# A change to a kernel

A Trainium2 kernel in raw Bass. Each change is traced through the code before it is run; then its result is given, and at the end why.

## The inputs

From the reference program:

~~~python
D_MODEL = 1024
BATCH = 1
SEQ = 128
DEPTH = 2
DEC_BATCH = 1
DEC_SEQ = 128
PAST_LEN = 128
GRID_W = 64
H_M = 4
DH_M = 128
H_R = 4
DH_R = 128
W_M = H_M * DH_M
W_R = H_R * DH_R
N_GATES = 4 * H_M
D_IN = 4 * W_M + N_GATES + 4 * W_R
SPLITS = [W_M, 2 * W_M, 3 * W_M, 4 * W_M, 4 * W_M + N_GATES,
          4 * W_M + N_GATES + W_R, 4 * W_M + N_GATES + 2 * W_R, 4 * W_M + N_GATES + 3 * W_R]
CHUNK = 128
D_FF = 2816
N_EXPERTS = 8
TOP_K = 2
N_DENSE = (DEPTH + 1) // 2
N_MOE = DEPTH // 2
ROPE_BASE = 10000.0
EPS = 1e-6
kernel_name = 'hybrid_mlstm_retention_diffusion_step'
~~~

The reference program's inputs, by name, type and shape:

~~~text
x_prompt: float32 [1, 128, 1024]
x_sample: float32 [1, 128, 1024]
state_mlstm_C: float32 [1, 2, 2, 4, 128, 128]
state_mlstm_n: float32 [1, 2, 2, 4, 128]
state_mlstm_m: float32 [1, 2, 2, 4]
state_ret_S: float32 [1, 2, 2, 4, 128, 128]
c: float32 [1, 1024]
c_ctx: float32 [1024]
norm1_g: float32 [2, 1024]
norm2_g: float32 [2, 1024]
norm_f_g: float32 [1024]
w_ada: float32 [2, 1024, 6144]
b_ada: float32 [2, 6144]
w_in: float32 [2, 1024, 4112]
b_gates: float32 [2, 16]
ret_decay_logit: float32 [2, 2, 4]
mlstm_norm_g: float32 [2, 512]
ret_norm_g: float32 [2, 512]
w_out: float32 [2, 1024, 1024]
ffn_w_gate: float32 [1, 1024, 2816]
ffn_w_up: float32 [1, 1024, 2816]
ffn_w_down: float32 [1, 2816, 1024]
moe_w_router: float32 [1, 1024, 8]
moe_w_gate: float32 [1, 8, 1024, 2816]
moe_w_up: float32 [1, 8, 1024, 2816]
moe_w_down: float32 [1, 8, 2816, 1024]
~~~

## The kernel

This version passes the check below. Parts that the changes do not touch are left out, as marked.

~~~python
from contextlib import ExitStack
import numpy as np
import concourse.bass as bass
from concourse import mybir
ALU = mybir.AluOpType
ACT = mybir.ActivationFunctionType
F32 = mybir.dt.float32
F32R = mybir.dt.float32r
BF16 = mybir.dt.bfloat16
I32 = mybir.dt.int32
U32 = mybir.dt.uint32
AX_X = mybir.AxisListType.X
P = 128
S = 2
D = 1024
KT = D // P
DEPTH = 2
H = 4
WH = H * P
GATES = 4 * H
# ... lines 21 to 25 left out
NE = 8
# ... lines 27 to 29 left out
BLK = 512
HALF = 1024
RAW = 8
# ... lines 33 to 71 left out
class Stages:
    def __init__(self, sem, first, layer, last):
        self.sem = sem
        self.value = {(n, None): k + 1 for k, n in enumerate(first)}
        for l in range(DEPTH):
            base = len(self.value)
            self.value |= {(n, l): base + k + 1 for k, n in enumerate(layer(l))}
        base = len(self.value)
        self.value |= {(n, None): base + k + 1 for k, n in enumerate(last)}
        self.at = 0
    def done(self, ins, name, l=None):
        self.at += 1
        assert self.value[(name, l)] == self.at, (name, l, self.at)
        ins.then_inc(self.sem, 1)
    def wait(self, eng, name, l=None):
        eng.wait_ge(self.sem, self.value[(name, l)])
# ... lines 88 to 90 left out
ADA_NB = 4
ADA_W = S * ADA_NB
ADA_FILL = {("first", 0): 32,
# ... lines 94 to 103 left out
def static_units():
    left = [("ada", l, b, h, []) for l in range(DEPTH) for b in range(6 * D // BLK) for h in range(2)]
    units = []
    def ada(l, *steps):
        tiles = sum(ADA_FILL.get((step, l), 0) for step in steps)
# ... lines 109 to 125 left out
def bass_hybrid_backbone(nc, a, o):
    ctx = ExitStack()
    with ctx:
        base = 16512
        def at(name, offset, shape, dt=F32):
            return nc.alloc_sbuf_tensor_at(name, shape, dt, offset=base + offset)
        def sem(name):
            return ctx.enter_context(nc.semaphore(name))
        raw = [at(f"raw{n}", 8192 * n, [P, 2 * HALF]) for n in range(RAW)]
        top = 8192 * RAW
# ... lines 136 to 168 left out
        nath = at("nath", m, [P, S, D], F32R)
        natl = at("natl", m + 8192, [P, S, D], F32R)
        m += 16384
        yh = at("yh", m, [P, D], F32R)
        yl = at("yl", m + 4096, [P, D], F32R)
# ... lines 174 to 187 left out
        top = region + region_size
        x = at("x", top, [P, S, D])
        top += 8192
        XTh = [at("XTh0", top, [P, KT, P], F32R), at("XTh1", top + 8192, [P, KT, P], F32R)]
        XTl = [at("XTl0", top + 4096, [P, KT, P], F32R), at("XTl1", top + 12288, [P, KT, P], F32R)]
        hi4, lo4 = at("hi4", top + 8192, [P, HALF], F32R), at("lo4", top + 12288, [P, HALF], F32R)
        top += 16384
        N1 = at("N1", top, [P, S, D])
        N2 = at("N2", top + 8192, [P, S, KT, P])
# ... lines 197 to 201 left out
        small_at = [top]
# ... lines 203 to 210 left out
        modc = [small(f"modc{l}", [P, 48, S]) for l in range(DEPTH)]
# ... lines 212 to 215 left out
        adarow = small("adarow", [ADA_W, BLK])
        scol = small("scol", [P, KT, S])
        bg = small("bg", [P, DEPTH, GATES])
        retl = small("retl", [P, DEPTH, 2 * H])
# ... lines 220 to 222 left out
        m0b = small("m0b", [P, DEPTH, 2, H])
        m0r = small("m0r", [2 * H, DEPTH, 2])
        wr = small("wr", [P, KT, NE])
# ... lines 226 to 234 left out
        em = small("em", [P, 2, S, H])
        wi = small("wi", [P, 2, H])
# ... lines 237 to 246 left out
        ss = small("ss", [P, S, 8])
        ln_v = small("ln_v", [P, S, 8])
        rs = small("rs", [P, S, 8])
        rs2 = small("rs2", [P, S, 8])
# ... lines 251 to 260 left out
        stmp = small("stmp", [P, S, NE])
        keys = small("keys", [P, 2, S])
# ... lines 263 to 268 stand in the diff
        trib = cst[:, C_TRIB:C_TRIB + P]
        ones = cst[:, C_ONES:C_ONES + P]
        iota = cst[:, C_IOTA:C_IOTA + P]
        pb = ctx.enter_context(nc.psum_tensor("pb", [P, 8, BLK], F32))
        def bank(n):
            return pb[:, n, :]
        def tiles(n):
            return pb[:, n, :].rearrange("p (t c) -> p t c", c=P)
# ... lines 277 to 282 stand in the diff
        ffn_silu, ffn_prod = sem("ffn_silu"), sem("ffn_prod")
        ffn_tr, ffn_hTh, ffn_hTl = (sem(n) for n in ("ffn_tr", "ffn_hTh", "ffn_hTl"))
        job_silu, job_prod = sem("job_silu"), sem("job_prod")
        job_tr, job_hTh, job_hTl = (sem(n) for n in ("job_tr", "job_hTh", "job_hTl"))
        sel_ready, ptr_mm, pt_ready = sem("sel_ready"), sem("ptr_mm"), sem("pt_ready")
        sel_step, key_step = sem("sel_step"), sem("key_step")
        gath_mm, xh_ready, xl_ready = sem("gath_mm"), sem("xh_ready"), sem("xl_ready")
        yh_ready, yl_ready, scat_mm, acc_done = sem("yh_ready"), sem("yl_ready"), sem("scat_mm"), sem("acc_done")
# ... lines 291 to 311 stand in the diff
        for n, u in enumerate(units):
            for k, size in enumerate(u[-1]):
                halves.append((n, k * HALF, size))
        halves_before = [sum(len(u[-1]) for u in units[:n]) for n in range(len(units) + 1)]
        def through(kind, l, b):
            return halves_before[1 + max(n for n, u in enumerate(units) if u[:3] == (kind, l, b))]
        ffn_first = halves_before[min(n for n, u in enumerate(units) if u[0] == "ffn")]
# ... lines 319 to 343 left out
        def _(sp):
            loads = [
# ... lines 346 to 350 left out
                (rowsB[32:48, :], a["norm2_g"].rearrange("l (r p) -> (l r) p", p=P)),
# ... lines 352 to 372 stand in the diff
                else:
                    sp.wait_ge(lo_done, halves_before[n + 1])
            for n, unit in enumerate(units):
# ... lines 376 to 378 left out
                cols = {"gates": GATES, "ffn": (BLK if b < 20 else F - 5 * BLK) if b < 22 else D}.get(kind, BLK)
                sp.dma_start(unit_view(raw[n % RAW], sum(sizes) or 2 * HALF, cols), source(unit))\
                    .then_inc(raw_ld[n % RAW], 16)
                if kind == "gates":
                    if l > 0:
                        pe_st.wait(sp, "o1", l - 1)
                        dve_st.wait(sp, "x2", l - 1)
# ... lines 386 to 389 left out
            def job(u, e):
                src = ffn_source(*(a[f"moe_w_{w}"][0][e] if isinstance(e, int) else
# ... lines 392 to 395 left out
                sp.dma_start(unit_view(raw[slot], 2 * HALF, cols), src).then_inc(moe_ld[slot], 16)
            for u in range(UNITS_FFN):
                if u < RAW:
                    wait_used(max(n for n in range(len(units)) if n % RAW == u))
                else:
                    sp.wait_ge(lo_done, n_static_halves + 2 * (last_user(RAW_MOE_SLOT, u) + 1))
                job(u, 0)
            dve_st.wait(sp, "route", 1)
            jobs = sp.value_load(jti[0:1, MAX_JOBS:MAX_JOBS + 1], min_val=NE, max_val=NE + 3)
            with sp.Fori(1, jobs) as i:
                e = sp.value_load(jti[0:1, bass.ds(i, 1)], min_val=0, max_val=NE - 1)
                for u in range(UNITS_FFN):
                    sp.wait_ge(lo_done, i * HALVES_FFN + (n_static_halves + 2 * (last_user(RAW_MOE_SLOT, u) + 1)))
                    job(u, e)
            pe_st.wait(sp, "gb2", 1)
            sp.dma_start(gfin[:, :], a["norm_f_g"].rearrange("(o n) -> o n", o=1).to_broadcast([P, D]))\
                .then_inc(gfin_ld, 16)
            dve_st.wait(sp, "yf")
            sp.dma_start(o["y_prompt"][0], yfin[:, 0, :]).then_inc(y_out, 16)
            sp.dma_start(o["y_sample"][0], yfin[:, 1, :]).then_inc(y_out, 16)
            sp.wait_ge(y_out, 32)
            sp.wait_ge(st_out, 16 * 8)
            sp.wait_ge(m_out, 16 * 4)
# ... lines 419 to 424 stand in the diff
                pool.dma_start(o["new_m"][0, l, 1:2, :], mrow[0:1, 1, 0, :]).then_inc(m_out, 16)
# ... lines 426 to 436 left out
        def _(act):
            chain = [0]
            pos = [0]
            def link(ins):
                chain[0] += 1
                ins.then_inc(act_chain, 1)
                act.wait_ge(act_chain, chain[0])
            def copy(out, in_, scale=1.0):
                return nc.scalar.activation(out, in_, ACT.Copy, scale=scale)
            def split(n=1):
                for _ in range(n):
                    q = pos[0]
                    u, off, size = halves[q]
                    if off == 0:
                        act.wait_ge(raw_ld[u % RAW], 16 * (u // RAW + 1))
                    if q >= HLS:
                        act.wait_ge(w_used, q - HLS + 1)
                    copy(hi[q % HLS][:, 0:size], raw[u % RAW][:, off:off + size]).then_inc(hi_done, 1)
                    pos[0] += 1
# ... lines 456 to 470 stand in the diff
                for s, step in enumerate((name + "a", name)):
                    pe_st.wait(act, step, l)
                    for k in range(2):
                        ins = copy(dst(s, k), tiles(4 + k))
                    act_st.done(ins, step, l)
            def ffn_act(split_half, pace, ns, i, first, silu, hTh, sems):
# ... lines 477 to 486 left out
                def do_hT(j):
                    nt = 4 if j < 5 else 2
                    for s in range(ns):
                        act.wait_ge(tr, i * (6 * ns) + (ns * j + s + 1))
                        copy(hTh[:, 4 * j:4 * j + nt, s, :], tiles(4 + s)[:, 0:nt, :]).then_inc(hTh_sem, 1)
                for h in range(HALVES_FFN):
# ... lines 493 to 495 left out
                            do_silu(j)
# ... lines 497 to 502 stand in the diff
            link(nc.scalar.activation(rtmp[:, :, :], rtmp[:, :, :], ACT.Exp))
# ... lines 504 to 525 stand in the diff
                def block_out(b):
                    act.wait_ge(w_used, through("in", l, b))
# ... lines 528 to 535 stand in the diff
                for h in range(H):
                    nc.scalar.activation(DS[:, h, :], cst[:, C_RELP:C_RELP + P], ACT.Exp,
                                         scale=rlg[:, l, h:h + 1])
                    ins = nc.scalar.activation(TR[:, h, :], cst[:, C_RELM:C_RELM + P], ACT.Exp,
                                               scale=rlg[:, l, H + h:H + h + 1])
                act_st.done(ins, "dse", l)
                dve_st.wait(act, "mc", l)
                act_st.done(nc.scalar.activation(em[:, :, :, :], mrow[:, :, :, :], ACT.Exp, scale=-1.0), "em", l)
                act_st.done(nc.scalar.activation(wi[:, :, :], dm[:, :, :], ACT.Exp), "wi", l)
# ... lines 545 to 548 left out
                for s in range(S):
# ... lines 550 to 554 left out
                    for d in range(2):
                        for h in range(H):
                            ins = nc.scalar.activation(ET[:, d, h, :], tiles(d)[:, h, :], ACT.Exp,
                                                       bias=Ac[:, d, s, h:h + 1])
# ... lines 559 to 574 left out
                ada_rows_out(3 * l + 1)
                gate_rows("gb1", l)
                dve_st.wait(act, "hv", l)
                rsqrt(ss[:, :, :], 8, "hrs", l)
                pe_st.wait(act, "yt", l)
                for s in range(S):
                    for t in range(KT):
                        g = 48 + 4 * l + t if t < H else 56 + 4 * l + t - H
# ... lines 583 to 595 stand in the diff
            pe_st.wait(act, "nat", 1)
            for s in range(S):
                for k in range(2):
                    ins = copy(nath[:, s, k * BLK:(k + 1) * BLK], bank(2 * s + k))
            act_st.done(ins, "nath", 1)
            dve_st.wait(act, "top", 1)
            act_st.done(nc.scalar.activation(wts[:, 1, :], wts[:, 0, :], ACT.Exp), "we", 1)
            def gather_hi(n):
                act.wait_ge(gath_mm, n + 1)
                for k in range(2):
                    copy(XTh[0][:, 4 * k:4 * k + 4, :], tiles(6 + k)).then_inc(xh_ready, 1)
            def y_hi(n):
                act.wait_ge(w_used, n * HALVES_FFN + n_static_halves)
                act.wait_ge(pt_ready, n)
                for c in range(2):
                    copy(yh[:, c * BLK:(c + 1) * BLK], bank(2 + c), gs[:, 0:1]).then_inc(yh_ready, 1)
            gather_hi(0)
            dve_st.wait(act, "route", 1)
            jobs = act.value_load(jti[0:1, MAX_JOBS:MAX_JOBS + 1], min_val=NE, max_val=NE + 3)
            with act.Fori(0, jobs) as i:
                def split_job(h):
# ... lines 617 to 622 left out
                    copy(hi[h % HLS_MOE][:, :],
# ... lines 624 to 626 left out
                    if h == GATHER_AFTER + PACE_JOB[0]:
                        gather_hi(i + 1)
# ... lines 629 to 636 stand in the diff
        def _(dve):
            chain = [0]
            pos = [0]
            v = nc.vector
            def link(ins):
                chain[0] += 1
                ins.then_inc(dve_chain, 1)
                dve.wait_ge(dve_chain, chain[0])
            def split(n=1):
                for _ in range(n):
                    q = pos[0]
                    u, off, size = halves[q]
                    dve.wait_ge(hi_done, q + 1)
# ... lines 650 to 661 stand in the diff
                return v.scalar_tensor_tensor(out=out, in0=z, scalar=0.0, in1=softplus, op0=ALU.min,
                                              op1=ALU.subtract)
            def mean(n, width, name, l=None):
                dve_st.done(v.tensor_scalar(ss[:, :, 0:n], ss[:, :, 0:n], 1.0 / width, EPS, ALU.mult, ALU.add),
                            name, l)
            def modulation(batch):
                dve.wait_ge(ada_turned, batch + 1)
                l, b = batch // 3, batch % 3 * ADA_NB
                bias = colsA[:, 48 * l + 4 * b:48 * l + 4 * (b + ADA_NB)]
                v.tensor_tensor(
                    modc[l][:, 4 * b:4 * (b + ADA_NB), :].rearrange("p (b t) s -> p b t s", t=4),
                    bank(7)[:, 0:4 * ADA_W].rearrange("p (t b s) -> p b t s", t=4, s=S),
                    bias.rearrange("p (b t o) -> p b t o", t=4, o=1).to_broadcast([P, ADA_NB, 4, S]), ALU.add)\
                    .then_inc(ada_cols, 1)
            def norm(k, l):
# ... lines 677 to 686 stand in the diff
                g0 = (16 if k == 1 else 32) + 8 * l
                comp = 1 if k == 1 else 4
                dve_st.done(v.scalar_tensor_tensor(
                    out=scol[:, :, :], in0=modc[l][:, 8 * comp:8 * comp + 8, :], scalar=1.0,
# ... lines 691 to 716 stand in the diff
                lag, t_after = pace
                def do_prod(j):
# ... lines 719 to 726 left out
                def do_hT(j):
                    nt = 4 if j < 5 else 2
                    for s in range(ns):
                        dve.wait_ge(hTh_sem, i * (6 * ns) + (ns * j + s + 1))
                        v.tensor_tensor(hTl[:, 4 * j:4 * j + nt, s, :], tiles(4 + s)[:, 0:nt, :],
                                        hTh[:, 4 * j:4 * j + nt, s, :].bitcast(F32), ALU.subtract)\
                            .then_inc(hTl_sem, 1)
                for h in range(HALVES_FFN):
                    split_half(h)
                    for j in range(6):
                        if h == UP_END[j] + lag:
                            do_prod(j)
# ... lines 739 to 745 stand in the diff
            dve_st.done(v.memset(m0r[:, :, :], 0.0), "prep")
            pe_st.wait(dve, "cols")
            v.tensor_copy(colsA[:, :], bank(4)[:, 0:96])
            act_st.wait(dve, "csil")
            v.tensor_copy(colsB[:, :], bank(5)[:, 0:80])
# ... lines 751 to 756 stand in the diff
            for d in range(4):
                ins = v.tensor_scalar(dqk[:, :, d, :], rlg[:, :, d % 2 * H:(d % 2 + 1) * H],
                                      cst[:, C_POS + d:C_POS + d + 1], None, ALU.mult)
# ... lines 760 to 766 stand in the diff
                dve_st.done(negative_abs(nab[:, :, :], gt[:, :, 2 * H:4 * H]), "gates", l)
                def by_direction(t):
                    return t.rearrange("p s (d h) -> p d s h", d=2)
                def block_out(b):
                    dve.wait_ge(w_used, through("in", l, b))
# ... lines 772 to 779 stand in the diff
                        act_st.wait(dve, "gate_e", l)
                        for d in range(2):
                            ins = log_sigmoid(FL[:, d, :, :], gt[:, :, (2 + d) * H:(3 + d) * H],
                                              lp[:, :, d * H:(d + 1) * H])
                        dve_st.done(ins, "fl", l)
                    if b == 2:
                        pe_st.wait(dve, "bcum", l)
                        link(v.tensor_copy(Bc[:, :, :, :],
                                           bank(5)[:, 0:16].rearrange("p (d s h) -> p d s h", d=2, s=S)))
                        for d in range(2):
                            ins = v.tensor_tensor(Ac[:, d, :, :], gt[:, :, d * H:(d + 1) * H], Bc[:, d, :, :],
                                                  ALU.subtract)
# ... lines 792 to 798 stand in the diff
                                             ALU.max, ALU.max)
                        link(v.tensor_tensor_scan(MR[:, 1, ::-1], AR[:, 1, ::-1], AR[:, 1, ::-1],
                                                  m0r[:, l, 1:2], ALU.max, ALU.max))
                        dve_st.done(v.tensor_scalar(nMR[:, :, :], MR[:, :, :], -1.0, None, ALU.mult), "mr", l)
                    if b == 6:
                        pe_st.wait(dve, "mcol", l)
# ... lines 805 to 815 left out
                x1, x2 = qk[:, :, :, 0, :], qk[:, :, :, 1, :]
# ... lines 817 to 824 left out
                dve_st.done(v.tensor_tensor(x2, x2, rope2[:, :, :, :], ALU.add), "rope", l)
                dve_st.wait(dve, "rope", l)
                act_st.wait(dve, "dse", l)
# ... lines 828 to 832 left out
                for s in range(S):
# ... lines 834 to 849 left out
                    act_st.wait(dve, "wi", l)
# ... lines 851 to 907 left out
                dve_st.wait(dve, "yr1", l)
# ... lines 909 to 912 left out
                act_st.wait(dve, "hrs", l)
                act_st.wait(dve, "sig", l)
# ... lines 915 to 922 left out
                pe_st.wait(dve, "yt", l)
                act_st.wait(dve, "yh", l)
# ... lines 925 to 932 left out
                split(8)
                act_st.wait(dve, "gb1", l)
                residual([(s, c, 2 * c + s) for c in range(2) for s in range(S)],
                         lambda s, c: through("out", l, c), "x1", l)
                norm(2, l)
                if l == 0:
                    ffn_dve(lambda h: split(1), PACE_DENSE, S, 0, ffn_first, silu_d, act_d, hTh_d, hTl_d,
                            (ffn_silu, ffn_prod, ffn_tr, ffn_hTh, ffn_hTl))
# ... lines 941 to 946 stand in the diff
                for k in range(2):
                    c = slice(k * BLK, (k + 1) * BLK)
                    ins = v.tensor_tensor(natl[:, s, c], bank(2 * s + k), nath[:, s, c].bitcast(F32), ALU.subtract)
            dve_st.done(ins, "natl", 1)
# ... lines 951 to 958 left out
            dve_st.wait(dve, "top", 1)
# ... lines 960 to 964 left out
            dve_st.done(v.tensor_tensor(MK[:, :, :], M1[:, :, :], M2[:, :, :], ALU.add), "masks", 1)
            act_st.wait(dve, "we", 1)
# ... lines 967 to 989 left out
            dve_st.done(v.tensor_copy(jti[:, :], jtf[:, :]), "route", 1)
# ... lines 991 to 995 left out
            def select_sum():
                v.tensor_tensor(Pr[:, :, :], P1[:, :, :], P2[:, :, :], ALU.add).then_inc(sel_ready, 1)
# ... lines 998 to 1012 left out
            def accumulate(n, s):
                for c in range(2):
                    dve.wait_ge(scat_mm, n * 4 + (2 * s + c + 1))
                    v.tensor_tensor(N1[:, s, c * BLK:(c + 1) * BLK], bank(6 + c),
                                    N1[:, s, c * BLK:(c + 1) * BLK], ALU.add).then_inc(acc_done, 1)
# ... lines 1018 to 1021 left out
            dve_st.wait(dve, "route", 1)
            jobs = dve.value_load(jti[0:1, MAX_JOBS:MAX_JOBS + 1], min_val=NE, max_val=NE + 3)
            with dve.Fori(0, jobs) as i:
                def split_job(h):
# ... lines 1026 to 1028 left out
                    v.tensor_tensor(lo[q][:, :], raw[RAW_MOE_SLOT[u]][:, h % 2 * HALF:(h % 2 + 1) * HALF],
                                    hi[q][:, :].bitcast(F32), ALU.subtract).then_inc(lo_done, 1)
# ... lines 1031 to 1047 left out
            y_lo(jobs)
            accumulate(jobs, 0)
# ... lines 1050 to 1058 stand in the diff
            refine(1)
            dve.wait_ge(gfin_ld, 16)
            for s in range(S):
                ins = v.scalar_tensor_tensor(out=yfin[:, s, :], in0=x[:, s, :], scalar=rs[:, s, 0:1],
                                             in1=gfin[:, :], op0=ALU.mult, op1=ALU.mult)
            dve_st.done(ins, "yf")
        @block.tensor
        def _(pe):
# ... lines 1067 to 1079 left out
            def gate_rows(name, l, comp):
                for s, step in enumerate((name + "a", name)):
                    if s:
                        act_st.wait(pe, name + "a", l)
                    for t in range(KT):
                        ins = mm(tiles(4 + t // 4)[:, t % 4, :],
                                 modc[l][:, 8 * comp + t, s:s + 1].to_broadcast([P, P]), ident,
# ... lines 1087 to 1097 stand in the diff
                def turns(j):
                    nt = 4 if j < 5 else 2
                    for s in range(ns):
# ... lines 1101 to 1103 left out
                        for t in range(nt):
                            ins = turn(tiles(4 + s)[:, t, :], act_t[:, s, t * P:(t + 1) * P])
                        ins.then_inc(tr, 1)
                for h in range(HALVES_FFN):
# ... lines 1108 to 1135 left out
                        if h == t_after[j]:
                            turns(j)
# ... lines 1138 to 1144 stand in the diff
            ada_at = [0]
            ada_unit = [n for n, u in enumerate(units) if u[0] == "ada"]
            def fill(step, l):
                for _ in range(ADA_FILL.get((step, l), 0)):
                    k, kt = divmod(ada_at[0], KT)
                    batch, j = divmod(k, ADA_NB)
                    u = ada_unit[2 * k + kt // 4]
                    if batch and j == kt == 0:
                        pe.wait_ge(ada_cols, batch)
# ... lines 1154 to 1159 left out
                    if kt % 4 == 3:
                        ins.then_inc(ada_sum, 1)
                    ada_at[0] += 1
            def ada_turns(batch):
                pe.wait_ge(ada_rows, batch + 1)
                for t in range(4):
                    ins = turn(bank(7)[:, t * ADA_W:(t + 1) * ADA_W], adarow[:, t * P:(t + 1) * P], ADA_W)
                ins.then_inc(ada_turned, 1)
            fill("first", 0)
            for l in range(DEPTH):
                if l:
                    dve_st.wait(pe, "x2", l - 1)
# ... lines 1172 to 1180 stand in the diff
                release(ins)
                for b in range(8):
# ... lines 1183 to 1194 left out
                    if b == 1:
                        dve_st.wait(pe, "fl", l)
# ... lines 1197 to 1199 left out
                    if b == 3:
                        dve_st.wait(pe, "ba", l)
# ... lines 1202 to 1205 left out
                    if b == 5:
                        dve_st.wait(pe, "mr", l)
# ... lines 1208 to 1226 left out
                for s in range(S):
# ... lines 1228 to 1230 left out
                    dve_st.wait(pe, "mc", l)
# ... lines 1232 to 1278 left out
                    else:
                        dve_st.wait(pe, "y1", l)
                        dve_st.wait(pe, "rope", l)
# ... lines 1282 to 1303 left out
                dve_st.wait(pe, "yr1", l)
# ... lines 1305 to 1307 left out
                dve_st.wait(pe, "yn", l)
# ... lines 1309 to 1313 left out
                dve_st.wait(pe, "yl", l)
# ... lines 1315 to 1327 left out
                if l == 0:
                    pe.wait_ge(ada_cols, 3 * l + 3)
                    gate_rows("gb2", l, 5)
                    fill("gb2", l)
                    dve_st.wait(pe, "xl2", l)
                    act_st.wait(pe, "gb2", l)
# ... lines 1334 to 1337 left out
                            fill(f"ffn{h // 2}", l)
# ... lines 1339 to 1345 stand in the diff
                             start=(kt == 0), stop=(kt == KT - 1))
            pe_st.done(ins, "router", 1)
            for s in range(S):
                for t in range(KT):
                    ins = turn(tiles(2 * s + t // 4)[:, t % 4, :], N2[:, s, t, :])
            pe_st.done(ins, "nat", 1)
            dve_st.wait(pe, "masks", 1)
# ... lines 1353 to 1365 left out
            def scatter(n, s):
                pe.wait_ge(yl_ready, n * 2 + 2)
                for c in range(2):
# ... lines 1369 to 1372 left out
                    mm(bank(6 + c), PT[:, s, :], yl[:, cols], start=False, stop=True).then_inc(scat_mm, 1)
            dve_st.wait(pe, "natl", 1)
            gather(0)
            dve_st.wait(pe, "route", 1)
# ... lines 1377 to 1422 left out
~~~

## The check

Each version is built for the chip and then run in the instruction-level simulator with its race detector on. The run must end, and the outputs must be finite and agree with the reference within bounds. A version can fail by a data race, a semaphore race, a deadlock, NaN or inf, wrong values, a read of memory that it has not written, or a refusal by the build. The simulator fills memory that was never written with NaN and refuses most reads of bytes that still belong to an earlier tile.

## Change 1, to the kernel above

~~~diff
--- before.py
+++ after.py
@@ -263,6 +263,7 @@
         wts = small("wts", [P, 2, S])
         jti = small("jti", [1, MAX_JOBS + 1], I32)
         gs = small("gs", [P, 1])
+        print("LEFT", 229368-base-small_at[0])
         assert base + small_at[0] <= 229368, base + small_at[0]
         ident = cst[:, C_ID:C_ID + P]
         trif = cst[:, C_TRIF:C_TRIF + P]
@@ -277,6 +278,7 @@
         raw_ld = [sem(f"raw_ld{n}") for n in range(RAW)]
         moe_ld = [sem(f"moe_ld{n}") for n in range(RAW)]
         hi_done, lo_done, w_used = sem("hi_done"), sem("lo_done"), sem("w_used")
+        cond_ld, m0r_ld = sem("cond_ld"), sem("m0r_ld")
         small_ld, state_ld, gfin_ld = sem("small_ld"), sem("state_ld"), sem("gfin_ld")
         ada_sum, ada_rows, ada_turned, ada_cols = (sem(f"ada_{n}") for n in ("sum", "rows", "turned", "cols"))
         in_evA, in_evD = sem("in_evA"), sem("in_evD")
@@ -291,21 +293,21 @@
         dve_chain, act_chain = sem("dve_chain"), sem("act_chain")
         st_out, m_out, n_out, y_out = sem("st_out"), sem("m_out"), sem("n_out"), sem("y_out")
         pe_st = Stages(sem("pe_stage"), ["cols"], lambda l: [
-            "xt1", "bcum", "arow", "mcol",
+            "xt1a", "xt1", "bcum", "arow", "mcol",
             "qk0", "mb0", "pqk0", "num0", "cst", "nst", "nrow", "qkr0", "pr0", "o0", "rst",
-            "qk1", "mb1", "pqk1", "num1", "qkr1", "pr1", "o1", "gb1a", "gb1", "yt", "xt2",
+            "qk1", "mb1", "pqk1", "num1", "qkr1", "pr1", "o1", "gb1a", "gb1", "yt", "xt2a", "xt2",
             *(["gb2a", "gb2"] if l == 0 else ["router", "nat", "rank", "gb2a", "gb2"])], [])
         act_st = Stages(sem("act_stage"), ["csil", "rlp", "rdec"], lambda l: [
-            "sq1", "rs1", "xh1", "gate_e", "dse", "em", "wi", "sig",
+            "sq1", "rs1", "xn1", "h1", "xh1a", "xh1", "gate_e", "dse", "em", "wi", "sig",
             "kt0", "et0", "stc", "ktr0", "rstc",
-            "kt1", "et1", "ktr1", "gb1a", "gb1", "hrs", "yh", "sq2", "rs2",
-            *(["xh2", "gb2a", "gb2"] if l == 0 else ["nath", "we", "gb2a", "gb2"])], ["sqf", "rsf"])
+            "kt1", "et1", "ktr1", "gb1a", "gb1", "hrs", "yh", "sq2", "rs2", "xn2", "h2",
+            *(["xh2a", "xh2", "gb2a", "gb2"] if l == 0 else ["nath", "we", "gb2a", "gb2"])], ["sqf", "rsf"])
         dve_st = Stages(sem("dve_stage"), ["prep", "cond", "rnab", "rarg"], lambda l: [
-            "v1", "xn1", "mod1", "h1", "xl1", "gates", "fl", "ba", "mr", "mc", "rope",
+            "v1", "rf1", "xn1", "mod1", "h1a", "xl1a", "xl1", "gates", "fl", "ba", "mr", "mc", "rope",
             "qt0", "st0", "vw", "y0", "nc", "nr", "qtr0", "str0", "vwr", "yr0",
-            "qt1", "st1", "y1", "qtr1", "str1", "yr1", "hv", "yn", "yl", "x1",
-            "v2", "xn2", "mod2", "h2",
-            *(["xl2", "x2"] if l == 0 else ["natl", "top", "masks", "route", "x2"])], ["vf", "yf"])
+            "qt1", "st1", "y1", "qtr1", "str1", "yr1", "hv", "yn", "yl", "x1a", "x1",
+            "v2", "rf2", "xn2", "mod2", "h2a",
+            *(["xl2a", "xl2", "x2a", "x2"] if l == 0 else ["natl", "top", "masks", "route", "x2a", "x2"])], ["vf", "yf"])
         units = static_units()
         n_static_halves = sum(len(u[-1]) for u in units)
         halves = []
@@ -352,21 +354,9 @@
                 (rowsB[48:56, :], a["mlstm_norm_g"].rearrange("l (r p) -> (l r) p", p=P)),
                 (rowsB[56:64, :], a["ret_norm_g"].rearrange("l (r p) -> (l r) p", p=P)),
                 (rowsB[64:80, :], a["state_mlstm_n"].rearrange("b l d h p -> (b l d h) p")),
-                (x[:, 0, :], a["x_prompt"][0]),
-                (x[:, 1, :], a["x_sample"][0]),
-                (bg[:, :, :], a["b_gates"].rearrange("(o l) g -> o l g", o=1).to_broadcast([P, DEPTH, GATES])),
-                (retl[:, :, :], a["ret_decay_logit"].rearrange("(o l) d h -> o l (d h)", o=1)
-                    .to_broadcast([P, DEPTH, 2 * H])),
-                (m0b[:, :, :, :], a["state_mlstm_m"].to_broadcast([P, DEPTH, 2, H])),
-                (wr[:, :, :], a["moe_w_router"][0].rearrange("(k p) e -> p k e", p=P)),
             ]
             for dst, src in loads:
-                sp.dma_start(dst, src).then_inc(small_ld, 16)
-            dve_st.wait(sp, "prep")
-            for l in range(DEPTH):
-                for d in range(2):
-                    sp.dma_start(m0r[H:2 * H, l, d:d + 1], a["state_mlstm_m"][0, l, d].rearrange("(h o) -> h o", o=1))\
-                        .then_inc(small_ld, 16)
+                sp.dma_start(dst, src).then_inc(cond_ld, 16)
             def wait_used(n):
                 if units[n][0] == "ada":
                     sp.wait_ge(ada_sum, sum(u[0] == "ada" for u in units[:n + 1]))
@@ -419,6 +409,11 @@
             sp.wait_ge(n_out, 16 * 2)
         @block.gpsimd
         def _(pool):
+            dve_st.wait(pool, "prep")
+            for l in range(DEPTH):
+                for d in range(2):
+                    pool.dma_start(m0r[H:2 * H, l, d:d + 1],
+                                   a["state_mlstm_m"][0, l, d].rearrange("(h o) -> h o", o=1)).then_inc(m0r_ld, 16)
             for l in range(DEPTH):
                 dve_st.wait(pool, "mc", l)
                 pool.dma_start(o["new_m"][0, l, 0:1, :], mrow[P - 1:P, 0, 0, :]).then_inc(m_out, 16)
@@ -456,15 +451,37 @@
             def rsqrt(src, n, name, l=None):
                 link(nc.scalar.activation(ln_v[:, :, 0:n], src, ACT.Ln))
                 act_st.done(nc.scalar.activation(rs[:, :, 0:n], ln_v[:, :, 0:n], ACT.Exp, scale=-0.5), name, l)
-            def norm_sums(name, l=None):
+            def norm_sums(name, step, l=None, l_step=None):
                 for s in range(S):
+                    if step:
+                        dve_st.wait(act, step + "a" * (1 - s), l_step)
                     ins = nc.scalar.activation(N1[:, s, :], x[:, s, :], ACT.Square, accum_out=ss[:, s, 0:1])
                 act_st.done(ins, name, l)
-            def x_hi(k, l):
-                dve_st.wait(act, f"h{k}", l)
-                for s in range(S):
-                    ins = copy(XTh[s][:, :, :], N2[:, s, :, :])
-                act_st.done(ins, f"xh{k}", l)
+            def ada_rows_out(batch):
+                act.wait_ge(ada_sum, 2 * ADA_NB * (batch + 1))
+                if batch:
+                    act.wait_ge(ada_turned, batch)
+                copy(adarow[:, :], bank(7)[0:ADA_W, :]).then_inc(ada_rows, 1)
+            def norm(k, l):
+                dve_st.wait(act, f"v{k}", l)
+                rsqrt(ss[:, :, 0:1], 1, f"rs{k}", l)
+                dve_st.wait(act, f"rf{k}", l)
+                act_st.done(copy(N1[:, 1, :], x[:, 1, :], rs[:, 1, 0:1]), f"xn{k}", l)
+                ada_rows_out(3 * l + (0 if k == 1 else 2))
+                dve_st.wait(act, f"mod{k}", l)
+                pe_st.wait(act, f"xt{k}", l)
+                shift = 0 if k == 1 else 24
+                for t in range(KT):
+                    ins = nc.scalar.activation(N2[:, 1, t, :], tiles(2 + t // 4)[:, t % 4, :], ACT.Identity,
+                                               scale=scol[:, t, 1:2], bias=modc[l][:, shift + t, 1:2])
+                act_st.done(ins, f"h{k}", l)
+                if (k, l) != (2, 1):
+                    for s, step in enumerate((f"xh{k}a", f"xh{k}")):
+                        if s == 0:
+                            dve_st.wait(act, f"h{k}a", l)
+                        else:
+                            act_st.wait(act, f"h{k}", l)
+                        act_st.done(copy(XTh[s][:, :, :], N2[:, s, :, :]), step, l)
             def n1_tiles(s, k):
                 return N1[:, s, k * BLK:(k + 1) * BLK].rearrange("p (t c) -> p t c", c=P)
             def gate_rows(name, l, dst=n1_tiles):
@@ -497,6 +514,17 @@
                     for j in range(6):
                         if h == t_after[j] + lag:
                             do_hT(j)
+            loads = [
+                (x[:, 0, :], a["x_prompt"][0]),
+                (x[:, 1, :], a["x_sample"][0]),
+                (bg[:, :, :], a["b_gates"].rearrange("(o l) g -> o l g", o=1).to_broadcast([P, DEPTH, GATES])),
+                (retl[:, :, :], a["ret_decay_logit"].rearrange("(o l) d h -> o l (d h)", o=1)
+                    .to_broadcast([P, DEPTH, 2 * H])),
+                (m0b[:, :, :, :], a["state_mlstm_m"].to_broadcast([P, DEPTH, 2, H])),
+                (wr[:, :, :], a["moe_w_router"][0].rearrange("(k p) e -> p k e", p=P)),
+            ]
+            for dst, src in loads:
+                act.dma_start(dst, src).then_inc(small_ld, 16)
             pe_st.wait(act, "cols")
             act_st.done(nc.scalar.activation(csil[:, :], bank(5)[:, 0:16], ACT.Silu), "csil")
             dve_st.wait(act, "rnab")
@@ -504,22 +532,12 @@
             act_st.done(nc.scalar.activation(rtmp[:, :, :], rtmp[:, :, :], ACT.Ln, bias=1.0), "rlp")
             dve_st.wait(act, "rarg")
             act_st.done(nc.scalar.activation(dqk[:, :, :, :], dqk[:, :, :, :], ACT.Exp), "rdec")
-            def ada_rows_out(batch):
-                act.wait_ge(ada_sum, 2 * ADA_NB * (batch + 1))
-                if batch:
-                    act.wait_ge(ada_turned, batch)
-                copy(adarow[:, :], bank(7)[0:ADA_W, :]).then_inc(ada_rows, 1)
             for l in range(DEPTH):
-                if l:
-                    dve_st.wait(act, "x2", l - 1)
-                else:
-                    act.wait_ge(small_ld, 16 * 15)
-                norm_sums("sq1", l)
-                dve_st.wait(act, "v1", l)
-                rsqrt(ss[:, :, 0:1], 1, "rs1", l)
-                ada_rows_out(3 * l)
-                x_hi(1, l)
-                split(1)
+                if l == 0:
+                    act.wait_ge(small_ld, 16 * 6)
+                norm_sums("sq1", "x2" if l else None, l, l - 1)
+                norm(1, l)
+                split(3)
                 dve_st.wait(act, "gates", l)
                 link(nc.scalar.activation(nab[:, :, :], nab[:, :, :], ACT.Exp))
                 act_st.done(nc.scalar.activation(lp[:, :, :], nab[:, :, :], ACT.Ln, bias=1.0), "gate_e", l)
@@ -528,8 +546,8 @@
                     c = b * BLK + (GATES if b >= 4 else 0)
                     copy(p[:, 0, c:c + BLK], bank(b % 2 * 2)).then_inc(in_evA, 1)
                 for b in range(8):
-                    split(2)
                     if b:
+                        split(2)
                         block_out(b - 1)
                     split(2)
                 block_out(7)
@@ -583,13 +601,9 @@
                         ins = copy(XTh[s][:, t, :], tiles(2 * s + t // 4)[:, t % 4, :], colsB[:, g:g + 1])
                 act_st.done(ins, "yh", l)
                 split(8)
-                dve_st.wait(act, "x1", l)
-                norm_sums("sq2", l)
-                dve_st.wait(act, "v2", l)
-                rsqrt(ss[:, :, 0:1], 1, "rs2", l)
-                ada_rows_out(3 * l + 2)
+                norm_sums("sq2", "x1", l, l)
+                norm(2, l)
                 if l == 0:
-                    x_hi(2, l)
                     gate_rows("gb2", l)
                     ffn_act(lambda h: split(1), PACE_DENSE, S, 0, ffn_first, silu_d, hTh_d,
                             (ffn_silu, ffn_prod, ffn_tr, ffn_hTh))
@@ -629,8 +643,7 @@
                 ffn_act(split_job, PACE_JOB, 1, i, n_static_halves, silu_m, hTh_m, (job_silu, job_prod, job_tr, job_hTh))
             y_hi(jobs)
             gate_rows("gb2", 1, lambda s, k: N2[:, s, 4 * k:4 * k + 4, :])
-            dve_st.wait(act, "x2", 1)
-            norm_sums("sqf")
+            norm_sums("sqf", "x2", None, 1)
             dve_st.wait(act, "vf")
             rsqrt(ss[:, :, 0:1], 1, "rsf")
         @block.vector
@@ -650,12 +663,17 @@
                     v.tensor_tensor(lo[q % HLS][:, 0:size], raw[u % RAW][:, off:off + size],
                                     hi[q % HLS][:, 0:size].bitcast(F32), ALU.subtract).then_inc(lo_done, 1)
                     pos[0] += 1
-            def refine(n):
+            def refine(n, name=None, l=None):
                 r_, t_, v_ = rs[:, :, 0:n], rs2[:, :, 0:n], ss[:, :, 0:n]
                 link(v.tensor_tensor(t_, r_, r_, ALU.mult))
                 link(v.tensor_tensor(t_, t_, v_, ALU.mult))
                 link(v.tensor_scalar(t_, t_, -0.5, 1.5, ALU.mult, ALU.add))
-                link(v.tensor_tensor(r_, r_, t_, ALU.mult))
+                ins = v.tensor_tensor(r_, r_, t_, ALU.mult)
+                if name:
+                    dve_st.done(ins, name, l)
+                    dve_st.wait(dve, name, l)
+                else:
+                    link(ins)
             def negative_abs(out, z):
                 return v.scalar_tensor_tensor(out=out, in0=z, scalar=-1.0, in1=z, op0=ALU.mult, op1=ALU.min)
             def log_sigmoid(out, z, softplus):
@@ -677,10 +695,8 @@
                 act_st.wait(dve, f"sq{k}", l)
                 mean(1, D, f"v{k}", l)
                 act_st.wait(dve, f"rs{k}", l)
-                refine(1)
-                for s in range(S):
-                    ins = v.tensor_scalar(N1[:, s, :], x[:, s, :], rs[:, s, 0:1], None, ALU.mult)
-                dve_st.done(ins, f"xn{k}", l)
+                refine(1, f"rf{k}", l)
+                dve_st.done(v.tensor_scalar(N1[:, 0, :], x[:, 0, :], rs[:, 0, 0:1], None, ALU.mult), f"xn{k}", l)
                 batch = 3 * l + (0 if k == 1 else 2)
                 modulation(batch)
                 dve.wait_ge(ada_cols, batch + 1)
@@ -691,26 +707,25 @@
                     in1=colsB[:, g0:g0 + 8].rearrange("p (t o) -> p t o", o=1).to_broadcast([P, KT, S]),
                     op0=ALU.add, op1=ALU.mult), f"mod{k}", l)
                 dve_st.wait(dve, f"mod{k}", l)
-                pe_st.wait(dve, f"xt{k}", l)
+                pe_st.wait(dve, f"xt{k}a", l)
                 shift = 0 if k == 1 else 24
-                for s in range(S):
-                    for t in range(KT):
-                        ins = v.tensor_scalar(N2[:, s, t, :], tiles(2 * s + t // 4)[:, t % 4, :],
-                                              scol[:, t, s:s + 1], modc[l][:, shift + t, s:s + 1],
-                                              ALU.mult, ALU.add)
-                dve_st.done(ins, f"h{k}", l)
+                for t in range(KT):
+                    ins = v.tensor_scalar(N2[:, 0, t, :], tiles(t // 4)[:, t % 4, :],
+                                          scol[:, t, 0:1], modc[l][:, shift + t, 0:1], ALU.mult, ALU.add)
+                dve_st.done(ins, f"h{k}a", l)
                 if (k, l) != (2, 1):
-                    act_st.wait(dve, f"xh{k}", l)
-                    for s in range(S):
-                        ins = v.tensor_tensor(XTl[s][:, :, :], N2[:, s, :, :], XTh[s][:, :, :].bitcast(F32),
-                                              ALU.subtract)
-                    dve_st.done(ins, f"xl{k}", l)
+                    for s, step in enumerate((f"xh{k}a", f"xh{k}")):
+                        act_st.wait(dve, step, l)
+                        dve_st.done(v.tensor_tensor(XTl[s][:, :, :], N2[:, s, :, :], XTh[s][:, :, :].bitcast(F32),
+                                                    ALU.subtract), f"xl{k}" + "a" * (1 - s), l)
             def residual(banks, summed, name, l):
                 for n, (s, c, bk) in enumerate(banks):
                     cols = slice(c * BLK, (c + 1) * BLK)
                     dve.wait_ge(w_used, summed(s, c))
                     link(v.tensor_tensor(upd[:, n % 2, :], bank(bk), N1[:, s, cols], ALU.mult))
                     ins = v.tensor_tensor(x[:, s, cols], x[:, s, cols], upd[:, n % 2, :], ALU.add)
+                    if n + 1 == 2 + (name == "x1"):
+                        dve_st.done(ins, name + "a", l)
                 dve_st.done(ins, name, l)
             def ffn_dve(split_half, pace, ns, i, first, silu, act_t, hTh, hTl, sems):
                 silu_sem, prod, tr, hTh_sem, hTl_sem = sems
@@ -739,7 +754,7 @@
                     for j in range(6):
                         if h == t_after[j] + lag:
                             do_hT(j)
-            dve.wait_ge(small_ld, 16 * 15)
+            dve.wait_ge(cond_ld, 16 * 9)
             v.tensor_copy(identb[:, :], ident)
             v.tensor_scalar(negm[:, 0, :], trif, 1.0, BIG, ALU.subtract, ALU.mult)
             v.tensor_scalar(negm[:, 1, :], trib, 1.0, BIG, ALU.subtract, ALU.mult)
@@ -751,6 +766,7 @@
             link(v.memset(cond[:, :, :], 0.0))
             dve_st.done(v.tensor_copy(cond[:, :, ADA_W - S:ADA_W], csil[:, :].rearrange("p (s k) -> p k s", s=S)),
                         "cond")
+            dve.wait_ge(small_ld, 16 * 6)
             dve_st.done(negative_abs(rtmp[:, :, :], retl[:, :, :]), "rnab")
             act_st.wait(dve, "rlp")
             link(log_sigmoid(rlg[:, :, :], retl[:, :, :], rtmp[:, :, :]))
@@ -760,7 +776,7 @@
             dve_st.done(ins, "rarg")
             for l in range(DEPTH):
                 norm(1, l)
-                split(1)
+                split(3)
                 dve.wait_ge(w_used, through("gates", l, 0))
                 link(v.tensor_tensor(gt[:, :, :], bank(4)[:, 0:S * GATES].rearrange("p (s g) -> p s g", s=S),
                                      bg[:, l:l + 1, :].to_broadcast([P, S, GATES]), ALU.add))
@@ -772,8 +788,8 @@
                     c = b * BLK + (GATES if b >= 4 else 0)
                     v.tensor_copy(p[:, 1, c:c + BLK], bank(b % 2 * 2 + 1)).then_inc(in_evD, 1)
                 for b in range(8):
-                    split(2)
                     if b:
+                        split(2)
                         block_out(b - 1)
                     split(2)
                     if b == 0:
@@ -792,7 +808,7 @@
                         dve_st.done(ins, "ba", l)
                     if b == 4:
                         pe_st.wait(dve, "arow", l)
-                        dve.wait_ge(small_ld, 16 * 19)
+                        dve.wait_ge(m0r_ld, 16 * 4)
                         link(v.tensor_copy(AR[:, :, :],
                                            bank(5)[0:2 * H, 0:2 * P].rearrange("p (d c) -> p d c", d=2)))
                         v.tensor_tensor_scan(MR[:, 0, :], AR[:, 0, :], AR[:, 0, :], m0r[:, l, 0:1],
@@ -941,6 +957,7 @@
                     act_st.wait(dve, "gb2", l)
                     residual([(s, c, 2 * s + c) for s in range(S) for c in range(2)],
                              lambda s, c: ffn_first + HALVES_FFN, "x2", l)
+            pe_st.wait(dve, "xt2", 1)
             v.memset(N1[:, :, :], 0.0)
             act_st.wait(dve, "nath", 1)
             for s in range(S):
@@ -1050,9 +1067,9 @@
             accumulate(jobs, 1)
             act_st.wait(dve, "gb2", 1)
             dve.wait_ge(acc_done, jobs * 4 + 4)
-            link(v.tensor_tensor(N1[:, :, :], N1[:, :, :], N2[:, :, :, :].rearrange("p s t c -> p s (t c)"),
-                                 ALU.mult))
-            dve_st.done(v.tensor_tensor(x[:, :, :], x[:, :, :], N1[:, :, :], ALU.add), "x2", 1)
+            for s, step in enumerate(("x2a", "x2")):
+                link(v.tensor_tensor(N1[:, s, :], N1[:, s, :], N2[:, s, :, :].rearrange("p t c -> p (t c)"), ALU.mult))
+                dve_st.done(v.tensor_tensor(x[:, s, :], x[:, s, :], N1[:, s, :], ALU.add), step, 1)
             act_st.wait(dve, "sqf")
             mean(1, D, "vf")
             act_st.wait(dve, "rsf")
@@ -1087,11 +1104,11 @@
                                  start=True, stop=True)
                     pe_st.done(ins, step, l)
             def norm_turns(k, l):
-                dve_st.wait(pe, f"xn{k}", l)
-                for s in range(S):
+                for s, stages in enumerate((dve_st, act_st)):
+                    stages.wait(pe, f"xn{k}", l)
                     for t in range(KT):
                         ins = turn(tiles(2 * s + t // 4)[:, t % 4, :], N1[:, s, t * P:(t + 1) * P])
-                pe_st.done(ins, f"xt{k}", l)
+                    pe_st.done(ins, f"xt{k}" + "a" * (1 - s), l)
             def ffn_pe(take_half, pace, ns, i, xt, act_t, hTh, hTl, down_banks, sems, extra):
                 silu_sem, prod, tr, hTl_sem = sems
                 t_after = pace[1]
@@ -1138,7 +1155,7 @@
                     extra(h)
             def release(ins):
                 ins.then_inc(w_used, 1)
-            pe.wait_ge(small_ld, 16 * 15)
+            pe.wait_ge(cond_ld, 16 * 9)
             turn(bank(4)[:, 0:96], rowsA[:, :], 96)
             pe_st.done(turn(bank(5)[:, 0:80], rowsB[:, :], 80), "cols")
             dve_st.wait(pe, "cond")
@@ -1172,9 +1189,9 @@
                 norm_turns(1, l)
                 ada_turns(3 * l)
                 fill("xt1", l)
-                dve_st.wait(pe, "xl1", l)
                 q = take()
-                for s in range(S):
+                for s, step in enumerate(("xl1a", "xl1")):
+                    dve_st.wait(pe, step, l)
                     for kt in range(KT):
                         ins = product(bank(4)[:, s * GATES:(s + 1) * GATES], XTh[s][:, kt, :], XTl[s][:, kt, :], q,
                                       slice(kt * GATES, (kt + 1) * GATES), kt == 0, kt == KT - 1)
@@ -1339,7 +1356,8 @@
                     ffn_pe(lambda h: take(), PACE_DENSE, S, 0, list(zip(XTh, XTl)), act_d, hTh_d, hTl_d, (0, 1, 2, 3),
                            (ffn_silu, ffn_prod, ffn_tr, ffn_hTl), dense_extra)
                     fill("x2", l)
-            dve_st.wait(pe, "h2", 1)
+            dve_st.wait(pe, "h2a", 1)
+            act_st.wait(pe, "h2", 1)
             for s in range(S):
                 for kt in range(KT):
                     ins = mm(bank(4)[:, NE * s:NE * s + NE], N2[:, s, kt, :], wr[:, kt, :],
~~~

### Trace

1. Diff by hunk.
 - A `print`. Semaphores `cond_ld`, `m0r_ld`.
 - Stage lists: `xt{k}a`, `h{k}a`, `xl{k}a`, `xh{k}a`, `x1a`, `x2a`, `rf{k}`; on the ACT list `xn{k}` and `h{k}`.
 - SP keeps the row and constant loads on `cond_ld`; ACT issues `x`, `bg`, `retl`, `m0b`, `wr` on `small_ld`; Pool issues the four `m0r` loads on `m0r_ld`.
 - ACT `norm_sums` waits per stream. ACT `norm` takes stream 1: `N1[:,1]`, `N2[:,1]`, banks 2 and 3.
 - Both engines' splits move from 1 to 3, with none at the top of b=0.
 - DVE `refine` takes a stage, `norm` takes stream 0, `residual` gets a mid stage, the N1 memset waits for `xt2`, and the last x2 goes per stream.
 - PE: `norm_turns` per stream, start wait on `cond_ld`, gates wait per stream, router wait on both engines.

2. Load counts. Does `cond_ld >= 16*9` count nine DMAs? Lines 346 to 350 are left out, five one-line entries if the old total of 15 holds: 5 + `norm2_g` + three more rows = 9, and 9 + 6 moved = 15. `small_ld` waits for 96 = 6·16 and `m0r_ld` for 64 = 4·16. Each wait is for the full count, so no partial DMA completion can satisfy it.

3. First readers of the moved loads. DVE reads `retl` after its new `dve.wait_ge(small_ld, 16 * 6)`, and `bg`, `x`, `m0b` later still. ACT waits for 96 before Square on `x`. PE reads `wr` only after `dve_st.wait(pe, "h2a", 1)`, which DVE reaches after its own wait. `m0r` rows 4 to 7: Pool waits `prep`, the increment of the memset; the scan waits 64. SP loses its `prep` wait, so `raw[0..7]` may fill earlier. What sat in raw before prep? Raw is at offset 0 to 65536, and later allocations start at `top = 8192 * RAW`. The ninth raw load waits for `ada_sum`, which PE produces after `cols` and `cond`. Closed.

4. Stage order, asserted at build. ACT for k=1: `sq1, rs1, xn1, h1, xh1a, xh1, gate_e`; the code calls done in that order. For (2,1): `sq2, rs2, xn2, h2`, then `nath`, because the split copies are skipped. DVE: `v1, rf1, xn1, mod1, h1a, xl1a, xl1, gates`; for (2,1) `h2a` is followed by `natl`. PE: `xt1a, xt1, bcum`. Each matches. The suffix `"a" * (1 - s)` gives "a" for s=0 and nothing for s=1.

5. `residual`: x1 has banks (0,c0),(1,c0),(0,c1),(1,c1). The mid stage fires when n+1 == 3, at (0,c1): stream 0 is complete. x2 has (0,0),(0,1),(1,0),(1,1) and fires at n+1 == 2, again complete. ACT's Square then overwrites `N1[:,0]`; could DVE still read it? Both stream-0 multiplies precede that add and are linked, and what remains reads `N1[:,1]`, guarded by the full stage. `ss[:,0,0:1]` is next read by `mean`, after `sq`.

6. The rs hand-over. ACT writes `rs`, DVE waits `rs1`, refines in place, increments `rf1` and waits on it itself. ACT waits `rf1` before `copy(N1[:, 1, :], x[:, 1, :], rs[:, 1, 0:1])`. DVE writes `N1[:,0]` after ACT's Square finished, through `sq1`. The halves are disjoint. A per-partition scale on ACT with Copy is legal: ScalarE takes scale as a [P,1] pointer operand.

7. `norm_turns`. s=0 waits DVE `xn`, writes banks 0 and 1, increments `xt{k}a`; s=1 waits ACT `xn`, writes banks 2 and 3, increments `xt{k}`. DVE reads 0 and 1 only after `xt{k}a`; ACT reads 2 and 3 only after `xt{k}`. The Trainium skill page on PSUM makes two engines in one bank and quadrant an error; here the banks are disjoint at every moment. Old residual reads of all four banks precede DVE's `xn`. The next PE writes to banks 0 to 3 follow `xl1`, which follows `xh1`, hence `h1`.

8. ACT's affine: `ACT.Identity` with scale `scol[:, t, 1:2]` and bias `modc[l][:, shift + t, 1:2]` is scale·in + bias, up to rounding the same value as mult then add. Who wrote the bias? k=1: batch 3l fills columns 0 to 15, including shift 0..7 and scale 8..15. k=2: shift 24..31 comes from batch 3l+1 and scale 32..39 from 3l+2; `mod2` follows both on DVE. `scol` is rewritten for k=2 only after `sq2`, after ACT's `h1`.

9. Can `ada_rows_out` now deadlock? ACT signals `xn` before waiting on `ada_sum`; PE therefore finishes the turns, then waits for `ada_rows` in `ada_turns`. ACT copies bank 7, PE turns, DVE modulates and signals `mod`, and ACT continues. `xt` is awaited after that. No cycle.

10. N2, XTh and XTl. ACT copies `N2[:,0]` after `h{k}a`, and `N2[:,1]` after its own `h{k}`. XTh is overwritten after `xt2`, behind PE's output products. DVE's `N2[:,0]` write at k=2 follows `sq2`, after ACT's previous copy; ACT's `N2[:,1]` write follows `v2`, after DVE's `xl1` read. XTl waits for each `xh`.

11. Splits. Old trips: 1 + 2 + 2 = 5 through b=0; new: 3 + 2 = 5; later trips are four each. With gates at q0, ACT's third needs `w_used >= q0 + 3 - HLS`. HLS is left out; at 3 or more this needs nothing new, and at 2 it needs only the gates product, whose low half DVE can make from the first split. DVE's three need only ACT's three. Whether SP's left-out lines 386 to 389 add a wait is not shown.

12. Layer 1. PE waits `h2a` and ACT `h2` before the router and nat turns read N2 and write banks 4 and 0 to 3. The memset of N1 waits `xt2`, which covers PE's reads of both halves and, through `xn2`, ACT's write. Even without that line, DVE's wait on `ada_turned` in `modulation` covers it. In the last x2, ACT's Square of stream 0 waits `x2a`, and DVE's remaining work is stream 1.

13. Build limits: no SBUF is added, only two semaphores, and `print` emits nothing. The Pool DMA does not cast, and Pool may issue it.

14. Weighing: no fault is found on printed lines. The riskiest access is the memset of N1 against PE's and ACT's use of `N1[:,1]`, covered by `pe_st.wait(dve, "xt2", 1)`. The residual doubt is in the left-out SP lines and HLS. The forecast is a pass.

Verdict before the run: it passes the check (chance of passing: 87 in 100).

### Result

The version passed the check.

## Why change 1 passed

A near version deadlocked:

~~~text
DeadlockException: Deadlock detected!
simulate(): machine quiescent with 33 timeline(s) still parked — deadlock:
  core 0 I-193: parked on SemWait { wait: SyncWait { sync_type: semaphore, id: 124, ant_name: Some("ada_sum"), wait_mode: sem_ge_imm, wait_value: Some(1), wait_reg: None }, receive_overhead_ns: 0 }
  core 0 I-1949: parked on SemWait { wait: SyncWait { sync_type: semaphore, id: 119, ant_name: Some("cond_ld"), wait_mode: sem_ge_imm, wait_value: Some(160), wait_reg: None }, receive_overhead_ns: 7 }
[cut]
~~~

From that version to this one:

~~~diff
--- before.py
+++ after.py
@@ -755,5 +755,5 @@
                         if h == t_after[j] + lag:
                             do_hT(j)
-            dve.wait_ge(cond_ld, 16 * 10)
+            dve.wait_ge(cond_ld, 16 * 9)
             v.tensor_copy(identb[:, :], ident)
             v.tensor_scalar(negm[:, 0, :], trif, 1.0, BIG, ALU.subtract, ALU.mult)
@@ -1156,5 +1156,5 @@
             def release(ins):
                 ins.then_inc(w_used, 1)
-            pe.wait_ge(cond_ld, 16 * 10)
+            pe.wait_ge(cond_ld, 16 * 9)
             turn(bank(4)[:, 0:96], rowsA[:, :], 96)
             pe_st.done(turn(bank(5)[:, 0:80], rowsB[:, :], 80), "cols")
~~~

The load counts are where this change could break most easily. Nine `dma_start` calls carry `.then_inc(cond_ld, 16)`: five left-out entries, `norm2_g`, and the three `rowsB` entries after it. The old total of 15 less the six moved entries gives the same nine. They raise `cond_ld` to 144, and both `dve.wait_ge(cond_ld, 16 * 9)` and `pe.wait_ge(cond_ld, 16 * 9)` ask for exactly that.

The near version asked for `16 * 10` = 160 on both engines. Its message shows I-1949 parked on `cond_ld` at 160, a value no increment reaches. The message does not name the engine; it is likely DVE or PE. I-193, parked on `ada_sum` at 1, is likely SP's `wait_used`: PE never starts, so no ada product is counted. The deciding rule comes from the code and the message: a wait must not ask for more than all increments supply. The DMA page adds that only the full count means all data landed.

The six ACT loads give 96 for `small_ld`, matching `16 * 6`. The new cross-engine use of N1 is covered by `pe_st.wait(dve, "xt2", 1)` before the memset: PE's stream-1 turns read `N1[:,1]` until `xt2`. A version without that line was not run.

On a chip. No chip run of this version is shown, and a pass in the simulator leaves that open.

The trace in hindsight. The forecast was right. Step 2 decided it: it reached nine entries and 9 + 6 = 15, the count that the near version had wrong by one. Step 12 closed the memset. Step 2 rested on left-out entries, which the near pair now confirms: 160 hangs and 144 passes. Step 3 took the ninth raw load's `ada_sum` wait from partly hidden lines; the message's wait on `ada_sum` for 1 fits it. Steps 8 and 11 rested on left-out lines too, the batch 3l+1 modulation and the value of HLS. The pass settles for the simulator that neither these nor the unseen SP lines cause a deadlock or a reported race.

To carry over. When DMA loads are divided among several issuing engines and semaphores, count the loads left on each semaphore and compare 16 times that number with every wait on it. A threshold one load too high parks its engines for ever.
